# A change to a kernel

A Trainium2 kernel in Tile for eight cores. Each change is traced through the code before it is run; then its result is given, and at the end why.

## The inputs

From the reference program:

~~~python
D_MODEL = 1024
BATCH = 1
SEQ = 256
DEPTH = 2
CHUNK = 64
Q_BLOCK = 128
HEAD_DIM = 64
N_HEADS_DIFF = 4
N_HEADS_SB = 4
N_HEADS_FOX = 4
DIFF_VDIM = 2 * HEAD_DIM
WIDTH_DIFF = N_HEADS_DIFF * DIFF_VDIM
WIDTH_SB = N_HEADS_SB * HEAD_DIM
WIDTH_FOX = N_HEADS_FOX * HEAD_DIM
N_BRANCH = 3
ROPE_THETA = 10000.0
N_EXPERTS = 8
TOP_K = 2
D_FF = 3584
ALPHA = (2 * DEPTH) ** 0.25
BETA = (8 * DEPTH) ** -0.25
N_DENSE = (DEPTH + 1) // 2
N_MOE = DEPTH // 2
SPLIT_SIZES = (
    N_HEADS_DIFF * 2 * HEAD_DIM,
    N_HEADS_DIFF * 2 * HEAD_DIM,
    WIDTH_DIFF,
    WIDTH_SB, WIDTH_SB, WIDTH_SB,
    WIDTH_FOX, WIDTH_FOX, WIDTH_FOX,
    N_HEADS_FOX,
    N_BRANCH * D_MODEL,
)
N_IN = sum(SPLIT_SIZES)
kernel_name = "hybrid_diff_stickbreak_fox_moe_deepnorm"
~~~

The reference program's inputs, by name, type and shape, before any split over the cores:

~~~text
x: bfloat16 [1, 256, 1024]
ln_in_g: bfloat16 [1024]
ln_in_b: bfloat16 [1024]
w_in: bfloat16 [2, 1024, 6148]
b_forget: bfloat16 [2, 4]
lam_q1: bfloat16 [2, 64]
lam_k1: bfloat16 [2, 64]
lam_q2: bfloat16 [2, 64]
lam_k2: bfloat16 [2, 64]
diff_norm_g: bfloat16 [2, 128]
w_up_diff: bfloat16 [2, 512, 1024]
w_up_sb: bfloat16 [2, 256, 1024]
w_up_fox: bfloat16 [2, 256, 1024]
w_out: bfloat16 [2, 1024, 1024]
ln_mix_g: bfloat16 [2, 1024]
ln_mix_b: bfloat16 [2, 1024]
ln_ffn_g: bfloat16 [2, 1024]
ln_ffn_b: bfloat16 [2, 1024]
w_gate_dense: bfloat16 [1, 1024, 3584]
w_up_dense: bfloat16 [1, 1024, 3584]
w_down_dense: bfloat16 [1, 3584, 1024]
w_router: bfloat16 [1, 1024, 8]
b_router: bfloat16 [1, 8]
w_gate_moe: bfloat16 [1, 8, 1024, 3584]
w_up_moe: bfloat16 [1, 8, 1024, 3584]
w_down_moe: bfloat16 [1, 8, 3584, 1024]
~~~

## The kernel

This version passes the check below. Parts that the changes do not touch are left out, as marked.

~~~python
import math
import numpy as np
import concourse.bass as bass
from concourse import mybir
S = 256
D = 1024
DFF = 3584
FFC = DFF // 8
NIN = 6148
ALPHA = 4.0 ** 0.25
AF = mybir.ActivationFunctionType
AL = mybir.AluOpType
AX = mybir.AxisListType
GROUPS = [list(range(8))]
ALL = ("core_a", "core_b", "hbm")
def input_shard_spec():
    return {
        "w_up_diff": (None, None, ALL),
        "w_up_sb": (None, None, ALL),
        "w_up_fox": (None, None, ALL),
        "w_out": (None, ALL, None),
        "w_gate_dense": (None, None, ALL),
# ... lines 23 to 64 left out
    tb[:, 256:512] = np.arange(256)[None]
    lsel = np.zeros((2, 256), np.float32)
    lsel[0, 0:128] = 1.0
    lsel[1, 128:256] = 1.0
    b = ml_dtypes.bfloat16
    return cf, cb.astype(b), cg.astype(b), tb.astype(b), lsel, eye.astype(b)
def kernel(tc, ins, outs):
    nc = tc.nc
    bf = mybir.dt.bfloat16
    f32 = mybir.dt.float32
    f32r = mybir.dt.float32r
    pid = nc.sync.partition_id()
    sf = nc.sync.snap(pid // 4)
    head = nc.sync.snap(pid % 4)
    h64 = nc.sync.snap(head * 64)
    hd64 = nc.sync.snap(head * 64 * (1 - sf))
    cf_np, cb_np, cg_np, tb_np, lsel_np, eye_np = _tables()
    d_cf = nc.inline_tensor(cf_np, name="tab_cf")
    d_id = nc.inline_tensor(eye_np, name="tab_id")
    d_cb = nc.inline_tensor(cb_np, name="tab_cb")
    d_cg = nc.inline_tensor(cg_np, name="tab_cg")
    d_tb = nc.inline_tensor(tb_np, name="tab_tb")
    d_ls = nc.inline_tensor(lsel_np, name="tab_ls")
    from contextlib import ExitStack
    with ExitStack() as st:
        big = st.enter_context(tc.sbuf_pool(name="big", bufs=1))
        act = st.enter_context(tc.sbuf_pool(name="act", bufs=1))
        pp = st.enter_context(tc.psum_pool(name="pp", bufs=7))
        pw_ = st.enter_context(tc.psum_pool(name="pwarm", bufs=1))
        stm = ExitStack()
        mix = stm.enter_context(tc.sbuf_pool(name="mix", bufs=1))
        con = wrk = mix
        def bank(dt=f32, n=512):
            return pp.tile([128, n], dt, tag="bank", name="bank")
        def pace(i, after):
            tc.add_manual_dep(i.ins, after.ins.name, mybir.DependencyInfo(mybir.DependencyClass.Sync, mybir.DependencyReason.DATA), reason="pace")
        def ld(out, in_, after=None, eng=None):
            d = (eng or nc.sync).dma_start(out=out, in_=in_)
            if after is not None:
                pace(d, after)
            return d
        sched = st.enter_context(tc.manual_schedule(engines={mybir.EngineType.SP}))
        nc.scalar.preload_act_table_set("natural_log_exp_and_others")
        xa = con.tile([128, 2, D], bf, tag="mt", name="xa")
        xsrc = ins["x"][0].rearrange("(t p) f -> t p f", p=128)
        ld(out=xa[:, 0, :], in_=xsrc[0])
        ld(out=xa[:, 1, :], in_=xsrc[1], eng=nc.scalar)
        idt = act.tile([128, 128], bf, name="idt")
        ld(out=idt[:], in_=d_id[:, :])
        ident = idt[:]
        xt = con.tile([32, D], bf, tag="sg", name="xt")
        wtile = act.tile([128, 512], bf, name="wtile")
        nc.vector.memset(wtile[:], 0.5)
        wbank = pw_.tile([128, 512], f32, name="wbank")
        onest = act.tile([128, 128], bf, name="onest")
        nc.vector.memset(onest[:], 1.0 / 1024)
        onesm = onest[:]
        def warm(n, cols=512):
            for _ in range(n):
                tc.keep_in_program_order(nc.tensor.matmul(wbank[:, 0:cols], onesm, wtile[:, 0:cols], start=True, stop=True))
        warm(8)
        prow = con.tile([82, 128], bf, name="prow")
        prow0 = con.tile([16, 128], bf, name="prow0")
        ld(out=prow0[0:8, :], in_=ins["ln_in_g"][:].rearrange("(c f) -> c f", f=128), eng=nc.scalar)
        ld(out=prow0[8:16, :], in_=ins["ln_in_b"][:].rearrange("(c f) -> c f", f=128), eng=nc.scalar)
        lamt = con.tile([2, 4, 64], bf, name="lamt")
        lsel = con.tile([2, 256], f32, name="lsel")
        small = [(lamt[:, i, :], ins[nm][:, :]) for i, nm in enumerate(("lam_q1", "lam_k1", "lam_q2", "lam_k2"))]
        small.append((lsel[:], d_ls[:, :]))
        small2 = []
        for i, nm in enumerate(("ln_mix_g", "ln_mix_b", "ln_ffn_g", "ln_ffn_b")):
            small2.append((prow[16 * i : 16 * i + 16, :], ins[nm][:, :].rearrange("l (c f) -> (l c) f", f=128)))
        small2.append((prow[64:66, :], ins["diff_norm_g"][:, :]))
        for t in small2 + small:
            ld(*t, eng=nc.gpsimd)
        WQ = 385
        KB = 1024
        OFF_DN = 90 * KB
        def load_qkv(l, after=None, mid=None):
            w = mix.tile([128, 8, WQ], bf, tag="wqkv", name=f"wqkv{l}")
            wi = ins["w_in"][l]
            for i, (bd, bs) in enumerate(((0, 1536), (64, 2304), (512, 1792), (576, 2560), (1024, 2048), (1088, 2816))):
                if i == 4 and mid:
                    mid()
                off = h64 + hd64 + sf * (bs - bd) + bd
                ld(out=w[:, :, 64 * i : 64 * i + 64], in_=wi[:, bass.ds(off, 64)].rearrange("(k p) f -> p k f", p=128), after=after)
            ld(out=w[:, :, 384:385], in_=wi[:, bass.ds(head + 3072, 1)].rearrange("(k p) f -> p k f", p=128), after=after)
            return w
        def load_gates(l, after=None):
            w = mix.tile([128, 8, 384], bf, tag="wgt", name=f"wgt{l}")
            for b in range(3):
                ld(out=w[:, :, b * 128 : b * 128 + 128],
                   in_=ins["w_in"][l][:, bass.ds(pid * 128 + (3076 + b * 1024), 128)].rearrange("(k p) f -> p k f", p=128), after=after)
            return w
        wsf = con.tile([128, 2, 4, 128], bf, name="wsf")
        nc.gpsimd.memset(wsf[64:128, 0], 0.0)
        nc.gpsimd.memset(wsf[0:64, 1], 0.0)
        def load_mix(l, after=None):
            wu = con.tile([128, 4, 128], bf, tag="wu", name=f"wu{l}")
            ld(out=wu[:], in_=ins["w_up_diff"][l].rearrange("(h p) f -> p h f", p=128), after=after)
            ld(out=wsf[0:64, 0], in_=ins["w_up_sb"][l].rearrange("(h p) f -> p h f", p=64), after=after)
            ld(out=wsf[64:128, 1], in_=ins["w_up_fox"][l].rearrange("(h p) f -> p h f", p=64), after=after)
            wo = con.tile([128, D], bf, tag="wo", name=f"wo{l}")
            ld(out=wo[:], in_=ins["w_out"][l], after=after)
            return wu, wo
        cf = con.tile([128, 648], f32, name="cf")
        cb = con.tile([128, 384], bf, name="cb")
        def load_tables():
            ld(out=cf[:], in_=d_cf[bass.ds(sf, 1), :, :].rearrange("o p f -> p (o f)"))
            ld(out=cb[:], in_=d_cb[bass.ds(sf, 1), :, :].rearrange("o p f -> p (o f)"))
        wq = [load_qkv(0, None, load_tables), None]
        ld(out=xt[:], in_=ins["x"][0, bass.ds(pid * 32, 32), :])
        bfg = con.tile([1, 2], bf, name="bfg")
        ld(out=bfg[:], in_=ins["b_forget"][:, bass.ds(head, 1)].rearrange("l o -> o l"))
        cgb = con.tile([128, 384], bf, name="cgb")
        ld(out=cgb[:], in_=d_cg[:, :])
        cg = con.tile([128, 384], f32r, name="cg")
        nc.gpsimd.tensor_copy(cg[:], cgb[:])
        sel, nsel, srms = cf[:, 640:641], cf[:, 641:642], cf[:, 642:643]
        vat = [con.tile([128, 2, 128], bf, name=f"vat{l}") for l in range(2)]
        for l in range(2):
            nc.gpsimd.memset(vat[l][:], 0.0)
        wg = [load_gates(0), None]
        wmix = [load_mix(0), None]
        wdgu = big.tile([128, 8, 2 * FFC], bf, offset=OFF_DN, name="wdgu")
        wdd = big.tile([128, 4, D], bf, offset=OFF_DN + 14 * KB, name="wdd")
        tb = act.tile([128, 512], bf, name="tb")
        ld(out=tb[:], in_=d_tb[:, :])
        wr = act.tile([128, 8, 9], bf, name="wr")
        ld(out=wdgu[:, :, 0:448], in_=ins["w_gate_dense"][0].rearrange("(k p) f -> p k f", p=128))
        ld(out=wr[:, :, 1:9], in_=ins["w_router"][0].rearrange("(k p) f -> p k f", p=128))
        ld(out=wr[:, :, 0:1], in_=ins["w_router"][0][:, bass.ds(pid, 1)].rearrange("(k p) f -> p k f", p=128))
        brt = act.tile([1, 9], bf, name="brt")
        ld(out=brt[:, 1:9], in_=ins["b_router"][:, :])
        ld(out=brt[:, 0:1], in_=ins["b_router"][:, bass.ds(pid, 1)])
        ones1 = act.tile([1, 128], bf, name="ones1")
        nc.vector.memset(ones1[:], 1.0)
        onesv = con.tile([128, 128], bf, name="onesv")
        nc.vector.memset(onesv[:], 1.0 / 128)
        eps5 = act.tile([128, 1], f32, name="eps5")
        nc.vector.memset(eps5[:], 1e-5)
        eps6 = con.tile([128, 1], f32, name="eps6")
        nc.vector.memset(eps6[:], 1e-6)
        prm0 = act.tile([128, 16], f32, name="prm0")
        pt0 = bank(bf, 1024)
        nc.tensor.transpose(pt0[:, 0:16], prow0[:], ident[0:16, 0:16])
        nc.vector.tensor_copy(prm0[:], pt0[:, 0:16])
        warm(3)
        st6 = con.tile([128, 2, 2, 6], f32, name="st6")
        mv = con.tile([128, 2, 2], f32, name="mv")
        lnx = con.tile([128, 2], f32, name="lnx")
        rsx = con.tile([128, 2], f32, name="rsx")
        xn = con.tile([128, 2, D], bf, tag="th", name="xn")
        NP = 4
        PC = ((0, 4), (4, 6), (6, 8))
        PM = ((0, 4), (4, 7), (7, 8))
        def new_hT():
            return [act.tile([128, 2, S], bf, tag=f"hT{i}", name=f"hT{i}") for i in range(NP)]
        def feat(tiles):
            return lambda c: tiles[c // 2][:, c % 2, :]
        hT = feat(new_hT())
        for t in range(2):
            for j in range(2):
                nc.vector.bn_stats(st6[:, t, j, :], xa[:, t, j * 512 : j * 512 + 512])
            nc.vector.bn_aggr(mv[:, t, :], st6[:, t, :, :])
            nc.scalar.activation(lnx[:, t : t + 1], mv[:, t, 1:2], AF.Ln, bias=eps5[:])
            nc.scalar.activation(rsx[:, t : t + 1], lnx[:, t : t + 1], AF.Exp, scale=-0.5)
        for t in range(2):
            nc.vector.tensor_scalar(out=xn[:, t, :], in0=xa[:, t, :], scalar1=mv[:, t, 0:1], scalar2=rsx[:, t : t + 1], op0=AL.subtract, op1=AL.mult)
        xb = [bank(bf, 1024) for _ in range(4)]
        for t in range(2):
            for c in range(8):
                nc.tensor.transpose(xb[c // 2][:, (c % 2) * 256 + t * 128 : (c % 2) * 256 + t * 128 + 128], xn[:, t, c * 128 : c * 128 + 128], ident)
            warm(1 if t == 0 else 3)
        for c in (0, 2, 1, 3, 4, 6, 5, 7):
            i, o = c // 2, (c % 2) * 256
            if i % 2 == 0 or c == 7:
                tc.keep_in_program_order(nc.vector.tensor_scalar(out=hT(c), in0=xb[i][:, o : o + 256], scalar1=prm0[:, c : c + 1], scalar2=prm0[:, 8 + c : 9 + c], op0=AL.mult, op1=AL.add))
            else:
                nc.scalar.activation(hT(c), xb[i][:, o : o + 256], AF.Identity, scale=prm0[:, c : c + 1], bias=prm0[:, 8 + c : 9 + c])
        prm = act.tile([128, 82], f32, name="prm")
        nc.vector.tensor_copy(prm[:, 0:16], prm0[:])
        def col8(i):
            return prm[:, i * 8 : i * 8 + 8].unsqueeze(2).to_broadcast([128, 8, 32])
        pin = tc.keep_in_program_order
        WA, WB, WC = 2, 2, 10
        def exchange(pairs, **kw):
            with tc.collective(replica_groups=GROUPS, shared_outs=[o[:] for o, _ in pairs], sems=len(pairs)) as cc:
                incs = [cc.remote_dma_broadcast_einops(o[:], src, remote_sem=sem, **kw) for (o, src), sem in zip(pairs, cc.sems)]
                for (o, _), sem, inc in zip(pairs, cc.sems, incs):
                    cc.wait_inc(sem, inc, acquire=[o[:]])
        def pl_act(name):
            return tc.keep_in_program_order(nc.scalar.preload_act_table_set(name))
        def layernorm(zp, gi, bi, outs_, filler=None, pc=PC):
            zb = act.tile([128, 2, 8, 32], bf, name="zb")
            for i, (lo, hi) in enumerate(pc):
                zi = [zb[:, a, lo:hi, :].rearrange("p c t -> p (c t)") for a in range(2)]
                nc.scalar.activation(zi[1], zp[i], AF.Square)
                nc.scalar.copy(zi[0], zp[i])
            def rest():
                ps = bank()
                for c in range(8):
                    m = nc.tensor.matmul(ps[:, 0:64].rearrange("p (a t) -> p a t", a=2), onesm, zb[:, :, c, :], start=c == 0, stop=c == 7)
                    tc.keep_in_program_order(m)
                    if c == 3 and filler:
                        warm(1)
                if filler:
                    filler()
                mom = act.tile([128, 32], f32, name="mom")
                nc.vector.tensor_copy(mom[:], ps[:, 0:32])
                mean = mom[:]
                m2 = act.tile([128, 32], f32, name="m2")
                nc.vector.tensor_tensor(out=m2[:], in0=mean, in1=mean, op=AL.mult)
                t1 = act.tile([128, 8, 32], f32, name="t1")
                var = act.tile([128, 32], f32, name="var")
                rstd = act.tile([128, 32], f32, name="rstd")
                def center(i):
                    lo, hi = pc[i]
                    nc.vector.tensor_tensor(out=t1[:, lo:hi, :], in0=zp[i].rearrange("p (c t) -> p c t", c=hi - lo), in1=mean.unsqueeze(1).to_broadcast([128, hi - lo, 32]), op=AL.subtract)
                center(2)
                nc.vector.tensor_tensor(out=var[:], in0=ps[:, 32:64], in1=m2[:], op=AL.subtract)
                center(1)
                center(0)
                lnv = act.tile([128, 32], f32, name="lnv")
                nc.scalar.activation(lnv[:], var[:], AF.Ln, bias=eps5[:])
                nc.scalar.activation(rstd[:], lnv[:], AF.Exp, scale=-0.5)
                t2 = act.tile([128, 8, 32], f32, name="t2")
                for cs in (slice(4, 8), slice(0, 4)):
                    nc.vector.tensor_tensor(out=t2[:, cs, :], in0=t1[:, cs, :], in1=col8(gi)[:, cs, :], op=AL.mult)
                t3 = act.tile([128, 8, 32], f32, tag="t1", name="t3")
                def scaled(i):
                    cs = slice(2 * i, 2 * i + 2)
                    pin(nc.vector.tensor_tensor(out=t3[:, cs, :], in0=t2[:, cs, :], in1=rstd[:].unsqueeze(1).to_broadcast([128, 2, 32]), op=AL.mult))
                scaled(0)
                for i in range(NP):
                    if i + 1 < NP:
                        scaled(i + 1)
                    pin(nc.vector.tensor_tensor(out=outs_[i], in0=t3[:, 2 * i : 2 * i + 2, :], in1=col8(bi)[:, 2 * i : 2 * i + 2, :], op=AL.add))
                return t3
            return rest()
        def gather_h(zp, gi, bi, hook=None, fill=WC):
            hs = [act.tile([128, 2, 32], bf, tag=f"hs{i}", name=f"hs{i}") for i in range(NP)]
            res = act.tile([128, 8, 32], f32, tag="res", name="res")
            t3 = layernorm(zp, gi, bi, [h[:] for h in hs], lambda: warm(fill))
            tiles = new_hT()
            exchange([(tiles[i], hs[i][:]) for i in range(NP)], repeat="R p c t -> S p c (R t)")
            a = nc.vector.tensor_tensor(out=res[:], in0=t3[:], in1=col8(bi), op=AL.add)
            if hook:
                hook(a)
            return feat(tiles), res
        def residual_psum(res, pc=PC, zp=None, which=range(3)):
            zp = zp or [bank()[:, 0 : (hi - lo) * 32] for lo, hi in pc]
            for i in which:
                lo, hi = pc[i]
                pin(nc.tensor.matmul(zp[i], aident[:], res[:, lo:hi, :].rearrange("p c t -> p (c t)"), start=True, stop=False, skip_group_check=True))
            return zp
        def pieces(name, pc):
            w = [2, 2] + [hi - lo for lo, hi in pc[1:]]
            t = [act.tile([128, 8, n, 32], bf, tag=f"{name}{i}", name=f"{name}{i}") for i, n in enumerate(w) if n < 3]
            if pc is PM:
                t.insert(2, big.tile([128, 8, 3, 32], bf, offset=(16 if name == "send" else 24) * KB, name=f"{name}2"))
            return t
        def new_send(pc=PC):
            return pieces("send", pc)
        def chunks(send, c, n):
            if c < 6 or send[2].shape[2] == 3:
                i = min(c // 2, 2)
            else:
                i = 3
            return send[i][:, :, c - 2 * i : c - 2 * i + n, :]
        def send_copy(send, c, src, scale=1.0):
            o = chunks(send, c, 1)[:, :, 0, :]
            src = src.rearrange("p (s t) -> p s t", s=8)
            if c % 2 == 0:
                return pin(nc.vector.tensor_scalar(out=o, in0=src, scalar1=scale, scalar2=None, op0=AL.mult))
            return pin(nc.scalar.activation(o, src, AF.Copy, scale=scale))
        def reduce_partials(send, a, res, hook=None, fill=True, pc=PC, zp=None):
            recv = pieces("recv", pc)
            if hook:
                hook(a)
            zp = residual_psum(res, pc, zp, (1,)) if zp else residual_psum(res, pc)
            if fill:
                warm(WA)
            exchange([(recv[i], send[i][:]) for i in range(NP)], rearrange="R p S c t -> S p R c t")
            for i in range(NP):
                z = zp[0][:, 64 * i : 64 * i + 64] if i < 2 else zp[i - 1]
                for r in range(8):
                    nc.tensor.matmul(z, ident, recv[i][:, r, :, :].rearrange("p c t -> p (c t)"), start=False, stop=r == 7, skip_group_check=True)
            return zp
        aident = act.tile([128, 128], f32, name="aident")
        nlam = con.tile([128, 2], f32, name="nlam")
        gdn = con.tile([128, 2], f32, name="gdn")
        lp = con.tile([2, 2, 64], f32, name="lp")
        ls2 = con.tile([2, 2], f32, name="ls2")
        le2 = con.tile([2, 2], f32, name="le2")
        ldif = con.tile([2, 2], f32r, name="ldif")
        lselr = con.tile([2, 256], f32r, name="lselr")
        nc.gpsimd.tensor_copy(lselr[:], lsel[:])
        def lambda1():
            pin(nc.vector.tensor_tensor(out=lp[:], in0=lamt[:, 0::2, :], in1=lamt[:, 1::2, :], op=AL.mult))
            pin(nc.vector.tensor_reduce(ls2[:], lp[:], axis=AX.X, op=AL.add))
        def lambda2():
            pin(nc.scalar.activation(le2[:], ls2[:], AF.Exp))
        def lambda3():
            pin(nc.vector.tensor_tensor(out=ldif[:], in0=le2[:, 1:2].to_broadcast([2, 2]), in1=le2[:, 0:1].to_broadcast([2, 2]), op=AL.subtract))
        pprm = []
        def parameters():
            pt, plam = bank(bf, 1024), bank()
            pin(nc.tensor.transpose(pt[:, 0:66], prow[0:66, :], ident[0:66, 0:66]))
            for l in range(2):
                pin(nc.tensor.matmul(plam[:, 2 * l : 2 * l + 2], lselr[:, l * 128 : l * 128 + 128], ldif[:], start=True, stop=True))
            pprm.extend((pt, plam))
        def parameters2():
            pt, plam = pprm
            pin(nc.vector.tensor_copy(prm[:, 16:82], pt[:, 0:66]))
            pin(nc.vector.scalar_tensor_tensor(out=nlam[:], in0=plam[:, 0:4:2], scalar=sel, in1=cf[:, 644:646], op0=AL.mult, op1=AL.add))
            nc.gpsimd.tensor_tensor(out=gdn[:], in0=prm[:, 80:82], in1=cf[:, 646:648], op=AL.mult)
            nc.gpsimd.tensor_scalar(out=gdn[:], in0=gdn[:], scalar1=nsel, scalar2=None, op0=AL.add)
        res0 = act.tile([128, 8, 32], f32, tag="res", name="res")
        px = bank(bf, 1024)
        zbx = con.tile([128, 2, 8, 32], bf, name="zbx")
        def input_residual():
            for c in range(8):
                pin(nc.tensor.transpose(px[:, c * 32 : c * 32 + 32], xt[:, c * 128 : c * 128 + 128], ident[0:32, 0:32]))
            nc.vector.tensor_scalar(out=aident[:], in0=ident, scalar1=ALPHA, scalar2=None, op0=AL.mult)
            nc.scalar.copy(zbx[:, 0].rearrange("p c t -> p (c t)"), px[:, 0:256])
            nc.scalar.activation(zbx[:, 1].rearrange("p c t -> p (c t)"), px[:, 0:256], AF.Square)
        mx = con.tile([128, 64], f32, name="mx")
        vx = con.tile([128, 2, 32], f32, name="vx")
        def input_residual2():
            ps = bank()
            for c in range(8):
                pin(nc.tensor.matmul(ps[:, 0:64].rearrange("p (a t) -> p a t", a=2), onesm, zbx[:, :, c, :], start=c == 0, stop=c == 7))
            return ps
        def input_residual3(ps):
            pin(nc.scalar.copy(mx[:], ps[:, 0:64]))
            pin(nc.gpsimd.tensor_tensor(out=vx[:, 0, :], in0=mx[:, 0:32], in1=mx[:, 0:32], op=AL.mult))
            pin(nc.gpsimd.tensor_tensor(out=vx[:, 1, :], in0=mx[:, 32:64], in1=vx[:, 0, :], op=AL.subtract))
        def input_residual4():
            lnv = con.tile([128, 32], f32, name="lnvx")
            rstd = con.tile([128, 32], f32, name="rstdx")
            pin(nc.scalar.activation(lnv[:], vx[:, 1, :], AF.Ln, bias=eps5[:]))
            return lnv, rstd
        def input_residual5(lnv, rstd):
            pin(nc.scalar.activation(rstd[:], lnv[:], AF.Exp, scale=-0.5))
            pin(nc.gpsimd.tensor_tensor(out=tx[0][:], in0=zbx[:, 0], in1=mx[:, 0:32].unsqueeze(1).to_broadcast([128, 8, 32]), op=AL.subtract))
            return rstd
        tx = [act.tile([128, 8, 32], f32, tag=tg, name="tx") for tg in ("t1", "t2")]
        def input_residual6(rstd):
            pin(nc.vector.tensor_tensor(out=tx[1][:], in0=tx[0][:], in1=rstd[:].unsqueeze(1).to_broadcast([128, 8, 32]), op=AL.mult))
            pin(nc.vector.tensor_tensor(out=tx[0][:], in0=tx[1][:], in1=col8(0), op=AL.mult))
            pin(nc.vector.tensor_tensor(out=res0[:], in0=tx[0][:], in1=col8(1), op=AL.add))
        def mixer(l, hT, res, h_up=None, h_red=None):
            w = wq[l]
            mm = nc.tensor.matmul
            pq, pk = bank(), bank()
            for b, lo, c0 in ((pq, 0, 0), (pq, 0, 2), (pk, 128, 0), (pq, 0, 4), (pq, 0, 6), (pk, 128, 2), (pk, 128, 4), (pk, 128, 6)) if l == 0 else ((pq, 0, 0), (pk, 128, 0), (pq, 0, 2), (pk, 128, 2), (pq, 0, 4), (pq, 0, 6), (pk, 128, 4), (pk, 128, 6)):
                for c in range(c0, c0 + 2):
                    pin(mm(b[:, 0:256], w[:, c, lo : lo + 128], hT(c), start=c == 0, stop=c == 7))
            pv = bank()
            def values(t, lo=0, hi=8):
                for c in range(lo, hi):
                    tc.keep_in_program_order(mm(pv[:, t * 256 : t * 256 + 129], hT(c)[:, t * 128 : t * 128 + 128], w[:, c, 256:385], start=c == 0 and t == 0, stop=c == 7, skip_group_check=True))
                if hi == 8:
                    tc.keep_in_program_order(mm(pv[:, t * 256 + 128 : t * 256 + 129], ones1[:], bfg[:, l : l + 1], start=False, stop=True, skip_group_check=True))
            qr = wrk.tile([128, 512], bf, name="qr")
            rope = []
            for i, src in enumerate((pq, pk)):
                qc = wrk.tile([128, 256], bf, name=f"qc{i}")
                qs = wrk.tile([128, 256], bf, name=f"qs{i}")
                tc.keep_in_program_order(nc.vector.tensor_tensor(out=qc[:], in0=src[:, 0:256], in1=cf[:, 0:256], op=AL.mult))
                tc.keep_in_program_order(nc.vector.tensor_tensor(out=qs[:], in0=src[:, 0:256], in1=cf[:, 256:512], op=AL.mult))
                rope.append((qc, qs))
            if l == 0:
                lambda1()
            def rotate(i):
                qc, qs = rope[i]
                b = bank()
                pin(mm(b[:, 0:256], ident, qc[:], start=True, stop=False))
                pin(mm(b[:, 0:256], cb[:, 256:384], qs[:], start=False, stop=True))
                if i == 0:
                    pin(nc.scalar.activation(qr[:, 0:256], b[:, 0:256], AF.Copy, scale=0.125))
                else:
                    pin(nc.vector.tensor_copy(qr[:, 256:512], b[:, 0:256]))
            q, k = qr[:, 0:256], qr[:, 256:512]
            kw = dict(skip_group_check=True)
            pg = []
            def gate(b, lo=0, hi=8):
                if not pg:
                    pg.extend((bank(), bank()))
                for c in range(lo, hi):
                    pin(mm(pg[b // 2][:, (b % 2) * 256 : (b % 2) * 256 + 256], wg[l][:, c, b * 128 : b * 128 + 128], hT(c), start=c == 0, stop=c == 7))
            vp = pv[:].rearrange("p (t f) -> p t f", t=2)
            fp = vp[:, :, 128]
            fa, fe, fl, lf = (wrk.tile([128, 2], f32, name=nm) for nm in ("fa", "fe", "fl", "lf"))
            lfb = wrk.tile([128, 2, 128], f32r, name="lfb")
            fgate = []
            fg = (
                lambda: fgate.append(pin(nc.scalar.activation(fa[:], fp, AF.Abs))),
                lambda: pin(nc.scalar.activation(fe[:], fa[:], AF.Exp, scale=-1.0)),
                lambda: pin(nc.scalar.activation(fl[:], fe[:], AF.Ln, bias=1.0)),
            )
            def forget():
                pin(nc.vector.scalar_tensor_tensor(out=lf[:], in0=fp, scalar=0.0, in1=fl[:], op0=AL.min, op1=AL.subtract))
                pin(nc.vector.tensor_scalar(out=lfb[:], in0=lf[:].unsqueeze(2).to_broadcast([128, 2, 128]), scalar1=nsel, scalar2=None, op0=AL.mult))
            v, v0, v1 = (wrk.tile([128, 2, 128], bf, name=nm) for nm in ("v", "v0", "v1"))
            va = vat[l]
            def weigh_values():
                pace(pin(nc.vector.tensor_copy(v[:], vp[:, :, 0:128])), fgate[0])
                pin(nc.gpsimd.tensor_scalar(out=va[:, :, 0:64], in0=v[:, :, 0:64], scalar1=nsel, scalar2=None, op0=AL.mult))
                pin(nc.gpsimd.tensor_scalar(out=v0[:], in0=v[:], scalar1=sel, scalar2=None, op0=AL.mult))
                pin(nc.gpsimd.tensor_tensor(out=v1[:], in0=v[:], in1=cf[:, 512:640].unsqueeze(1).to_broadcast([128, 2, 128]), op=AL.mult))
            sa, se, sl = (wrk.tile([128, 384], f32, name=nm) for nm in ("sa", "se", "sl"))
            su = wrk.tile([128, 384], f32r, name="su")
            sat = wrk.tile([128, 384], bf, name="sat")
            sbk = []
            def stick_scores():
                psb = bank()
                sbk.append(psb)
                pin(mm(psb[:, 0:128], ident, cb[:, 128:256], start=True, stop=False, **kw))
                pin(mm(psb[:, 256:384], ident, cb[:, 128:256], start=False, stop=False, **kw))
                pin(mm(psb[:, 0:256], k[0:64, 0:128], q[0:64, :], start=False, stop=False, **kw))
                pin(mm(psb[:, 256:384], k[0:64, 128:256], q[0:64, 128:256], start=False, stop=False, **kw))
            def stick_exp():
                pin(nc.scalar.activation(sa[:], sbk[0][:, 0:384], AF.Abs))
                pin(nc.scalar.activation(se[:], sa[:], AF.Exp, scale=-1.0))
            def stick_log():
                pin(nc.scalar.activation(sl[:], se[:], AF.Ln, bias=1.0))
            def stick_softplus():
                pin(nc.vector.scalar_tensor_tensor(out=su[:], in0=sbk[0][:, 0:384], scalar=0.0, in1=sl[:], op0=AL.max, op1=AL.add))
            def stick_suffix():
                psb = sbk[0]
                pin(mm(psb[:, 0:384], cg[:, 0:128], su[:], start=False, stop=False, **kw))
                pin(mm(psb[:, 128:256], cg[:, 256:384], su[:, 256:384], start=False, stop=True, **kw))
            def stick_weights():
                pin(nc.scalar.activation(sat[:], sbk[0][:, 0:384], AF.Exp))
            ss = []
            def scores():
                for m in range(2):
                    bl = [bank(), bank()]
                    r = slice(64 * m, 64 * m + 64)
                    pin(mm(bl[0][:, 0:128], ident, cb[:, 0:128], start=True, stop=False, **kw))
                    pin(mm(bl[1][:, 128:256], ident, cb[:, 0:128], start=True, stop=False, **kw))
                    pin(mm(bl[0][:, 0:128], q[r, 0:128], k[r, 0:128], start=False, stop=m == 0, **kw))
                    pin(mm(bl[1][:, 0:256], q[r, 128:256], k[r, 0:256], start=False, stop=m == 0, **kw))
                    ss.append(bl)
            def decay():
                pin(mm(ss[1][0][:, 0:128], lfb[:, 0, :], cg[:, 128:256], start=False, stop=True, **kw))
                pin(mm(ss[1][1][:, 0:256], lfb[:, 0, :], cg[:, 128:384], start=False, stop=False, **kw))
                pin(mm(ss[1][1][:, 128:256], lfb[:, 1, :], cg[:, 128:256], start=False, stop=True, **kw))
            nmx = [[wrk.tile([128, 1], f32, name=f"nmx{m}{qi}") for qi in range(2)] for m in range(2)]
            ssum = [[wrk.tile([128, 1], f32, name=f"ssum{m}{qi}") for qi in range(2)] for m in range(2)]
            rs = [[wrk.tile([128, 1], f32, name=f"rs{m}{qi}") for qi in range(2)] for m in range(2)]
            pr = [[wrk.tile([128, 128 * (qi + 1)], bf, name=f"pr{m}{qi}") for qi in range(2)] for m in range(2)]
            dg = wrk.tile([128, 2, 2, 128], bf, name="dg")
            wT = wrk.tile([128, 2, 384], bf, name="wT")
            blocks = ((0, 128), (128, 384))
            def smax(m, qi):
                lo, hi = blocks[qi]
                pin(nc.vector.tensor_reduce(nmx[m][qi][:], ss[m][qi][:, 0 : hi - lo], axis=AX.X, op=AL.max, negate=True))
            def sexp(m, qi):
                lo, hi = blocks[qi]
                pin(nc.scalar.activation(pr[m][qi][:], ss[m][qi][:, 0 : hi - lo], AF.Exp, bias=nmx[m][qi][:], accum_out=ssum[m][qi][:]))
            def diag(m, qi):
                if m == 0:
                    pin(nc.vector.tensor_scalar(out=dg[:, m, qi, :], in0=ident, scalar1=rs[m][qi][:], scalar2=None, op0=AL.mult))
                else:
                    pin(nc.vector.tensor_scalar(out=dg[:, m, qi, :], in0=ident, scalar1=rs[m][qi][:], scalar2=nlam[:, l : l + 1], op0=AL.mult, op1=AL.mult))
            def recip(m, qi):
                pin(nc.vector.reciprocal(rs[m][qi][:], ssum[m][qi][:]))
# ... lines 535 to 597 left out
            def ptrans(m):
                for i, qi in enumerate((0, 1, 1)):
                    pin(mm(pT[m][:, 128 * i : 128 * i + 128], pr[m][qi][:, 128 * (i // 2) : 128 * (i // 2) + 128], dg[:, m, qi, :], start=True, stop=True, **kw))
# ... lines 601 to 617 left out
            def weighted(vv, ww):
                nonlocal first
                for kb, wl, ol, n in ((0, 0, 0, 256), (1, 256, 128, 128)):
                    pin(mm(po[:, ol : ol + n], vv[:, kb, :], ww[:, wl : wl + n], start=first, stop=vv is v1, **kw))
                    first = False
# ... lines 623 to 627 left out
            osq = wrk.tile([128, 256], bf, name="osq")
            rms = wrk.tile([128, 256], f32, name="rms")
            osend = [mix.tile([128, 128], bf, tag=f"osend{t}", name=f"osend{t}") for t in range(2)]
            pms = [bank(), bank()]
            gate(2, 0, 4)
            for t in range(2):
                r = slice(t * 128, t * 128 + 128)
                pin(nc.scalar.activation(osq[:, r], po[:, r], AF.Square))
                mm(pms[t][:, 0:128], onesv[:], osq[:, r], start=True, stop=True)
            lms = wrk.tile([128, 256], f32, name="lms")
# ... lines 638 to 651 left out
            oall = [mix.tile([128, 8, 128], bf, tag=f"oall{t}", name=f"oall{t}") for t in range(2)]
# ... lines 653 to 658 left out
            th = wrk.tile([128, 3, 256], f32, tag="th", bufs=1, name="th")
# ... lines 660 to 664 left out
            mg = wrk.tile([128, 256], bf, name="mg")
            mt = wrk.tile([128, 2, 3, 128], f32, tag="mt", bufs=1, name="mt")
            ma = wrk.tile([128, 2, 128], f32, name="ma")
# ... lines 668 to 673 left out
            def mtt(t, b0, n):
                pin(nc.vector.scalar_tensor_tensor(out=mt[:, t, b0 : b0 + n], in0=th[:, b0 : b0 + n, t * 128 : t * 128 + 128], scalar=1.0,
                                                   in1=pu[t][b0 // 2][:, 0 : n * 128].rearrange("p (b t) -> p b t", b=n), op0=AL.add, op1=AL.mult))
# ... lines 677 to 694 left out
        def up_d(a):
            ld(out=wdgu[:, :, 512:896], in_=ins["w_up_dense"][0][:, 0:384].rearrange("(k p) f -> p k f", p=128), after=a)
            ld(out=wdgu[:, :, 448:512], in_=ins["w_up_dense"][0][:, 384:448].rearrange("(k p) f -> p k f", p=128), after=a)
        def dn_d(a):
            ld(out=wdd[:, 0:3, :], in_=ins["w_down_dense"][0][0:384, :].rearrange("(k p) f -> p k f", p=128), after=a)
            ld(out=wdd[:, 3, :], in_=ins["w_down_dense"][0][320:448, :], after=a)
        wme = {}
        moe_q = [(nm, j, i, k) for j in range(7) for nm in ("w_gate_moe", "w_up_moe") for i in range(2) for k in range(2)]
        def moe_load(n, a):
            for _ in range(n):
                if not moe_q:
                    break
                nm, j, i, k = moe_q.pop(0)
                if k == 0 and n == 99:
                    moe_q.pop(0)
                    k = None
                if (nm, j) not in wme:
                    wme[nm, j] = big.tile([128, 8, 512], bf, offset=8 * KB * len(wme), name=f"{nm}{j}")
                lo, hi = (0, 8) if k is None else (4 * k, 4 * k + 4)
                ld(out=wme[nm, j][:, lo:hi, i * 256 : i * 256 + 256], in_=ins[nm][0, 0, lo * 128 : hi * 128, j * 512 + i * 256 : j * 512 + i * 256 + 256].rearrange("(k p) f -> p k f", p=128), after=a)
        def window(n, *first):
            def hook(a):
                for f in first:
                    f(a)
                moe_load(n, a)
            return hook
        def load_qkv1(a):
            wq[1] = load_qkv(1, a)
        def load_mix1(a):
            wg[1] = load_gates(1, a)
            wmix[1] = load_mix(1, a)
# ... lines 726 to 728 left out
        aT = mix.tile([128, 4, 256], bf, tag="aT", name="aT")
        nc.gpsimd.memset(aT[0:64, 3, :], 0.0)
        for m in (0, 1, 2, 3):
# ... lines 732 to 736 left out
            sg = wrk.tile([128, 256], f32, tag="sg", name="sg")
# ... lines 738 to 766 left out
        ht = moe.tile([128, 2, D], bf, name="ht")
        hb = [[bank(bf, 1024) for t in range(2)] for i in range(2)]
        def transposes(i, t):
            for c in range(4):
                pin(nc.tensor.transpose(hb[i][t][:, c * 128 : c * 128 + 128], hT(4 * i + c)[:, t * 128 : t * 128 + 128], ident))
            if i + t < 2:
                nc.scalar.copy(ht[:, t, i * 512 : i * 512 + 512], hb[i][t][:, 0:512])
        for i, t in ((0, 0), (0, 1), (1, 0)):
            transposes(i, t)
        mx8 = moe.tile([128, 2, 8], f32, name="mx8")
# ... lines 777 to 779 left out
        selb = moe.tile([128, 2], bf, name="selb")
        nc.vector.tensor_tensor(out=selb[:], in0=own, in1=mx8[:, :, 1], op=AL.is_ge)
        sel = moe.tile([128, 2], f32, name="sel")
        nc.vector.tensor_tensor(out=sel[:], in0=own, in1=mx8[:, :, 1], op=AL.is_ge)
        le = moe.tile([128, 2], f32, name="le")
# ... lines 785 to 791 left out
        pos = moe.tile([128, 2], f32, name="pos")
        pin(nc.vector.tensor_copy(pos[:], ppos[:, 0:2]))
        so = moe.tile([128, 2, 256], bf, name="so")
# ... lines 795 to 799 left out
        for i in range(2):
            for k in range(7):
                t = moe.tile([128, 4, 512], bf, name=f"wdn{i}_{k}")
                ld(out=t[:], in_=ins["w_down_moe"][0, 0, k * 512 : k * 512 + 512, i * 512 : i * 512 + 512].rearrange("(k p) f -> p k f", p=128))
                wdn[i, k] = t
        def gather_tokens(hg):
            for i in range(4):
                b = bank()
                for j in range(2):
                    c = 2 * i + j
                    for t in range(2):
                        nc.tensor.matmul(b[:, j * 128 : j * 128 + 128], ht[:, t, c * 128 : c * 128 + 128], so[:, t, 0:128], start=t == 0, stop=t == 1)
                if i % 2 == 0:
                    nc.vector.tensor_copy(hg[:, 2 * i : 2 * i + 2, :].rearrange("p c s -> p (c s)"), b[:, 0:256])
                else:
                    nc.scalar.copy(hg[:, 2 * i : 2 * i + 2, :].rearrange("p c s -> p (c s)"), b[:, 0:256])
        def slot_weights(s0, n, wsl, pws):
            for t in range(2):
                nc.tensor.matmul(pws[0:n, 0:2], so[:, t, s0 : s0 + n], whl[:, t, :], start=t == 0, stop=t == 1)
            nc.vector.tensor_reduce(wsl[:], pws[0:n, 0:2], axis=AX.X, op=AL.add)
        def scatter_matrix(s0, sT, pst):
            for t in range(2):
                nc.tensor.transpose(pst[:, t * 128 : t * 128 + 128], so[:, t, s0 : s0 + 128], ident)
            nc.vector.tensor_copy(sT, pst[:, 0:256])
        def gate_up(j, hg, out, bg, bu):
            for nm, b in (("w_gate_moe", bg), ("w_up_moe", bu)):
                for i in range(4):
                    for c in range(8):
                        nc.tensor.matmul(b[:, i * 128 : i * 128 + 128], wme[nm, j][:, c, i * 128 : i * 128 + 128], hg[:, c, :], start=c == 0, stop=c == 7)
            sg = moe.tile([128, 512], bf, tag="sg", name="sg", bufs=2)
            pin(nc.scalar.activation(sg[:], bg[:], AF.Silu))
            nc.vector.tensor_tensor(out=out, in0=sg[:], in1=bu[:], op=AL.mult)
        hg = moe.tile([128, 8, 128], bf, name="hg", tag="hgy")
        gather_tokens(hg)
        y2s = [act.tile([128, 512], bf, tag=tg, name="y2") for tg in ("hT0", "hT3")]
        y2 = lambda c: y2s[c // 4][:, c % 4 * 128 : c % 4 * 128 + 128]
        a2 = act.tile([128, 512], bf, tag="hT1", name="a2")
        s2t = act.tile([128, 256], bf, tag="hT2", name="s2")
        s2 = s2t[:]
        ov = [act.tile([128, 2, 256], bf, tag=tg, name=f"ov{i}") for i, tg in enumerate(("t1", "t2", "zb"))]
# ... lines 840 to 843 left out
        wsl = moe.tile([128, 1], f32, name="wsl")
        sT = moe.tile([128, 256], bf, name="sT")
        aM = moe.tile([128, 28, 128], bf, name="aM")
        for j in range(7):
            gate_up(j, hg, aM[:, 4 * j : 4 * j + 4, :].rearrange("p j t -> p (j t)"), bank(), bank())
            if j == 0:
                ws = moe.tile([128, 2], f32, name="ws")
                pin(nc.vector.tensor_tensor(out=ws[:], in0=mx8[:, :, 0], in1=mx8[:, :, 1], op=AL.add))
                wd = moe.tile([128, 2], f32, name="wd")
                nc.vector.scalar_tensor_tensor(out=wd[:], in0=ws[:], scalar=-0.5, in1=le[:], op0=AL.mult, op1=AL.add)
                wt = moe.tile([128, 2], f32, name="wt")
                nc.scalar.activation(wt[:], wd[:], AF.Tanh)
                wv = moe.tile([128, 2], f32, name="wv")
                nc.vector.tensor_scalar(out=wv[:], in0=wt[:], scalar1=0.5, scalar2=0.5, op0=AL.mult, op1=AL.add)
                whl = moe.tile([128, 2, 2], bf, name="whl")
                nc.vector.tensor_copy(whl[:, :, 0], wv[:])
                nc.vector.tensor_tensor(out=whl[:, :, 1], in0=wv[:], in1=whl[:, :, 0], op=AL.subtract)
            elif j == 1:
                slot_weights(0, 128, wsl, bank())
# ... lines 863 to 866 left out
                cnt = moe.tile([1, 1], mybir.dt.int32, name="cnt")
                nc.vector.tensor_copy(cnt[:], pcnt[0:1, 0:1])
        ET = mybir.EngineType
        bx = [bank() for _ in range(4)]
        def overflow():
            n = nc.values_load(cnt[0:1, 0:1], engines=(ET.PE, ET.Activation, ET.DVE), min_val=0, max_val=256)
            with tc.If(n > 128):
                scatter_matrix(128, s2, bx[3][:].bitcast(bf))
                overflow_tokens(0)
                with tc.If(n > 192):
                    overflow_tokens(1)
                for i in range(3):
                    for j in range(2):
                        c = 2 * i + j
                        nc.tensor.matmul(bx[i % 2][:, j * 256 : j * 256 + 256], y2(c), s2, start=True, stop=True)
                    nc.vector.tensor_copy(ov[i][:].rearrange("p c t -> p (c t)"), bx[i % 2][:])
        def overflow_tokens(q):
            s0 = 128 + 64 * q
            w2 = moe.tile([64, 1], f32, name="w2", tag="w2")
# ... lines 886 to 889 left out
            h2 = moe.tile([128, 8, 64], bf, name="h2", tag="h2")
            nc.vector.tensor_copy(h2[:].rearrange("p c s -> p (c s)"), bx[0][:])
            for j in range(8):
                if j < 7:
# ... lines 894 to 898 left out
                    sg = moe.tile([128, 512], bf, tag="sg", name="sg", bufs=2)
# ... lines 900 to 907 left out
            yt = moe.tile([128, 8, 64], bf, name="yt", tag="h2")
# ... lines 909 to 914 left out
        yg = moe.tile([128, D], bf, name="yg", tag="hgy")
        send = new_send(PM)
        parts = ((0, 512), (512, 896), (896, 1024))
        py = [bank() for _ in parts]
# ... lines 919 to 961 left out
        ho = [moe.tile([128, 2, 32], bf, name=f"ho{i}") for i in range(NP)]
        layernorm(zz, 7, 9, [h[:] for h in ho], lambda: warm(8), pc=PM)
        fin = [moe.tile([32, 256], bf, tag="sg", bufs=2, name=f"fin{i}") if i < 2 else moe.tile([32, 256], bf, tag=("h2", "ht")[i - 2], name=f"fin{i}") for i in range(NP)]
# ... lines 965 to 972 left out
        fall = [big.tile([32, 8, 256], bf, offset=4 * KB * i, name=f"fall{i}") for i in range(NP)]
# ... lines 974 to 978 left out
~~~

## The check

Each version is built for the chip and then run in the instruction-level simulator with its race detector on. The run must end, and the outputs must be finite and agree with the reference within bounds. A version can fail by a data race, a semaphore race, a deadlock, NaN or inf, wrong values, a read of memory that it has not written, or a refusal by the build. The simulator fills memory that was never written with NaN and refuses most reads of bytes that still belong to an earlier tile. Tile gives a tile its slot at its first write; tiles of one tag take their slots in the order in which the code first writes them, while other ready work may be reordered; a deadlock over slots is found when the kernel is built.

## Change 1, to the kernel above

~~~diff
--- before.py
+++ after.py
@@ -270,19 +270,17 @@
                         warm(1)
                 if filler:
                     filler()
-                mom = act.tile([128, 32], f32, name="mom")
-                nc.vector.tensor_copy(mom[:], ps[:, 0:32])
-                mean = mom[:]
+                mean = ps[:, 0:32]
                 m2 = act.tile([128, 32], f32, name="m2")
-                nc.vector.tensor_tensor(out=m2[:], in0=mean, in1=mean, op=AL.mult)
+                nc.scalar.activation(m2[:], mean, AF.Square)
                 t1 = act.tile([128, 8, 32], f32, name="t1")
                 var = act.tile([128, 32], f32, name="var")
                 rstd = act.tile([128, 32], f32, name="rstd")
                 def center(i):
                     lo, hi = pc[i]
                     nc.vector.tensor_tensor(out=t1[:, lo:hi, :], in0=zp[i].rearrange("p (c t) -> p c t", c=hi - lo), in1=mean.unsqueeze(1).to_broadcast([128, hi - lo, 32]), op=AL.subtract)
+                pin(nc.vector.tensor_tensor(out=var[:], in0=ps[:, 32:64], in1=m2[:], op=AL.subtract))
                 center(2)
-                nc.vector.tensor_tensor(out=var[:], in0=ps[:, 32:64], in1=m2[:], op=AL.subtract)
                 center(1)
                 center(0)
                 lnv = act.tile([128, 32], f32, name="lnv")
~~~

### Trace

1. The diff, in order.
 - The tile `mom` ([128, 32] f32, pool `act`) and its `tensor_copy` from `ps[:, 0:32]` go; `mean` becomes the PSUM view `ps[:, 0:32]`.
 - `m2` is now written by `nc.scalar.activation(m2[:], mean, AF.Square)` instead of a Vector multiply.
 - `var` moves ahead of `center(2)` and is wrapped in `pin`.
 - `center(i)` is textually unchanged, but its `in1` is now PSUM through `mean`.

2. Operands of `m2`. ScalarE reads 32 fp32 values of PSUM at byte 0 of a bank and writes SBUF f32. That is legal. `Square` is already used in `layernorm` on `zp[i]`, also PSUM. The value is mean squared, as before. `m2` is written under its own name before `var` reads it.

3. Operands of `var`. `in0=ps[:, 32:64]` is PSUM and `in1=m2[:]` is SBUF, so there is one PSUM input. It is pinned on Vector and depends on ScalarE's `m2`. ScalarE's earlier work in this function is the squares and copies that feed the matmuls into `ps`; nothing on ScalarE before `m2` needs `var`. The later `Ln` needs `var` and comes after `m2` in program order. No cycle appears.

4. Operands of `center(i)`. The line is `in0=zp[i].rearrange(...)`, `in1=mean.unsqueeze(1).to_broadcast([128, hi - lo, 32])`. Where does `zp[i]` live? `gather_h(zp, ...)` passes it to `layernorm`. `residual_psum` builds it as `zp or [bank()[:, 0 : (hi - lo) * 32] for lo, hi in pc]`, and `bank` is `pp.tile(...)` with `pp` a `psum_pool`. `reduce_partials` returns that `zp` after accumulating matmuls into it. TensorE writes only PSUM, so `zp` must be PSUM.

5. Run the three trips for `pc=PC=((0, 4), (4, 6), (6, 8))`. `center(2)`: `in0` is a PSUM [128, 2, 32], `in1` is a PSUM view [128, 32] spread to [128, 2, 32]. `center(1)` has the same shapes. `center(0)`: [128, 4, 32] for both. For `PM`, widths are 1, 3 and 4. In every trip both tensor inputs of one Vector `tensor_tensor` are in PSUM.

6. Is that allowed? The Trainium skill's PSUM page states that a VectorE instruction may take at most one tensor input from PSUM, and that given two, trn2 reads the second as zeros and reports no error. The exemption is for pointer scalars and two match pairs; `mean` is a [128, 32] tensor operand broadcast over chunks, not a `[P, 1]` scalar, so it gets none. Before the change `mom` was an SBUF copy, which kept each `center` at one PSUM input.

7. Which way does this surface? Two routes are open. A builder or simulator that checks the operand rule refuses the instruction. One that models the silicon reads `mean` as zero, leaving `t1 = z` instead of `z - mean`. The printed code contains no other Vector instruction with two PSUM tensor inputs: `mtt` takes `th` (SBUF) and `pu` (a PSUM candidate), `scalar_tensor_tensor` for `su` takes one bank and `sl`, `nlam` takes `plam` and `cf`, and `lf` takes `fp` and `fl`. The rule is a hardware operand rule, known statically from the memory spaces, so a check at build time is the likely meeting point.

8. If it were let through with zeros, would the output differ enough? The residual means per token are not zero in general: after the previous LayerNorm affine the mean of `res` times ALPHA plus branch output over 1024 features may be small. Then the error might be modest. If the second input were read faithfully, the values would equal the old ones.

9. Remaining places: banks. `ps` is now held until `center(0)` instead of until `var`. No new `bank()` request stands between `var` and `center(0)`; `filler` only uses `wbank`. Later requests for a bank wait for `center(0)`, which depends on `zp` and `ps` alone, both complete. No slot cycle follows. ScalarE's read of `ps` and Vector's reads of the same bank are ordered by the tracker Tile keeps for same-bank pairs, so no collision arises there.

10. Space: one 128-byte-per-partition tile is removed from `act`, so nothing grows.

11. Weighing. The only fault found is certain on every schedule: three `center` calls per LayerNorm with two PSUM inputs. It is static, so a refusal by the build is met before any run. The second possibility is wrong values from a zeroed mean, and after that a pass if neither checker nor model enforces the rule. The forecast is that the build refuses the kernel at the first `center`.

Verdict before the run: the build refuses it (chance of passing: 14 in 100).

### Result

The version was refused by the build.

~~~text
AssertionError: tensor_tensor: in0 and in1 cannot both be in PSUM; an instruction reads at most one non-scalar input from PSUM (copy one to SBUF first)
~~~

## Trying a fix

Steps 5 and 6 found it. The message's in0 is `zp[i]` and its in1 is `mean`, now `ps[:, 0:32]`, in the `tensor_tensor` of `center(i)`. A repair can supply `center` with an SBUF mean; `m2` may still read PSUM.

~~~diff
--- before.py
+++ after.py
@@ -272,4 +272,6 @@
                     filler()
                 mean = ps[:, 0:32]
+                mom = act.tile([128, 32], f32, name="mom")
+                nc.vector.tensor_copy(mom[:], mean)
                 m2 = act.tile([128, 32], f32, name="m2")
                 nc.scalar.activation(m2[:], mean, AF.Square)
@@ -279,5 +281,5 @@
                 def center(i):
                     lo, hi = pc[i]
-                    nc.vector.tensor_tensor(out=t1[:, lo:hi, :], in0=zp[i].rearrange("p (c t) -> p c t", c=hi - lo), in1=mean.unsqueeze(1).to_broadcast([128, hi - lo, 32]), op=AL.subtract)
+                    nc.vector.tensor_tensor(out=t1[:, lo:hi, :], in0=zp[i].rearrange("p (c t) -> p c t", c=hi - lo), in1=mom[:].unsqueeze(1).to_broadcast([128, hi - lo, 32]), op=AL.subtract)
                 pin(nc.vector.tensor_tensor(out=var[:], in0=ps[:, 32:64], in1=m2[:], op=AL.subtract))
                 center(2)
~~~

Each `center` now has one PSUM input, `zp[i]`, and `var` has only `ps[:, 32:64]`. The copy brings back the 128 bytes per partition that the kernel had before, so space returns to its old total. `Square` on ScalarE and the pinned `var` remain and are untested; `m2` depends only on `ps`, so no cycle is expected. ScalarE and Vector share the bank of `ps`, where Tile orders them. The remaining risk is a small numerical or slot effect. Chance of passing: 93 in 100.

The patched version passed the check.

The patched version passed, so the run confirms the cause; it was not run on a chip. The patch cures the fault for the check: each `center` reads one PSUM operand. `Square` on ScalarE and the pinned, earlier `var` stay. What it gives up is the removal of `mom` and its Vector copy. That copy and `Square` read one bank, so Tile keeps them from overlapping.

## Why change 1 failed

The rule is in the Trainium skill's PSUM page: a VectorE instruction takes at most one tensor input from PSUM, pointer scalars aside. In the passing kernel `nc.vector.tensor_copy(mom[:], ps[:, 0:32])` protected these lines: it put the mean in SBUF before any `center` read it. ScalarE's `Square` has a single tensor input, so it may read the PSUM view directly.

On a chip. The build refuses this version, so no program exists and nothing reaches a chip.

The trace in hindsight. The forecast was right, for the right cause. Steps 4 to 6 decided it: they placed `zp` in PSUM by its allocator, found `mean` there as well, and denied it the scalar exemption. Step 7 left open whether the rule is enforced at build or modelled as zeros; the result settles that the build enforces it. Step 8 guessed at the size of the error, which the refusal leaves untested. Step 9's hold on `ps` until `center(0)` was not run: in the patched version `center` reads `mom`, and `var` is among the last readers of the bank. Step 9 also says too much in "Later requests for a bank wait for `center(0)`": `pp` has seven slots, and a later tile whose turn comes while another of them is free does not need the slot of `ps`.

To carry over. When a change replaces an SBUF copy with a direct view of a PSUM tile, check every Vector instruction that later reads that name for a second tensor input in PSUM, tracing the other operand back to the pool that allocated it.
